# A change to a kernel

A Trainium2 kernel in raw Bass. Each change is traced through the code before it is run; then its result is given, and at the end why.

## The inputs

From the reference program:

~~~python
D_MODEL = 1024
BATCH = 1
SEQ = 2048
DEPTH = 1
GRID_W = 64
FNET_GROUPS = 4
FNET_GROUP_DIM = 128
FNET_WIDTH = FNET_GROUPS * FNET_GROUP_DIM
NA_HEADS = 8
NA_HEAD_DIM = 64
NA_WIDTH = NA_HEADS * NA_HEAD_DIM
NA_ROW_WIN = 8
NA_COL_WIN = 16
RPB_ROWS = 2 * NA_ROW_WIN - 1
RPB_COLS = 2 * NA_COL_WIN - 1
N_BRANCHES = 2
IN_WIDTH = FNET_WIDTH + 3 * NA_WIDTH + N_BRANCHES * D_MODEL
D_FF = 2816
CONV_W = 3
RMS_EPS = 1e-6
kernel_name = "fnet_natten_gated_hybrid_encoder"
_drawn_inputs = setup_inputs
def setup_inputs(seed: int = 0) -> dict:
    key = jax.random.key(seed)
    ks = jax.random.split(key, 16)
    f32 = jnp.float32
    L, D = DEPTH, D_MODEL
    nrm = lambda k, shape, scale: jax.random.normal(k, shape, f32) * scale
    return {
        "x": jax.random.normal(ks[0], (BATCH, SEQ, D), f32),
        "norm1_g": 1.0 + nrm(ks[1], (L, D), 0.05),
        "w_in": nrm(ks[2], (L, D, IN_WIDTH), D ** -0.5),
        "b_gate": nrm(ks[3], (L, N_BRANCHES, D), 0.1),
        "rpb": nrm(ks[4], (L, NA_HEADS, RPB_ROWS, RPB_COLS), 0.5),
        "w_fa": nrm(ks[5], (L, FNET_WIDTH, D), FNET_WIDTH ** -0.5),
        "w_nb": nrm(ks[6], (L, NA_WIDTH, D), NA_WIDTH ** -0.5),
        "w_out": nrm(ks[7], (L, D, D), D ** -0.5),
        "norm2_g": 1.0 + nrm(ks[8], (L, D), 0.05),
        "w_up": nrm(ks[9], (L, D, 2 * D_FF), D ** -0.5),
        "conv_w": nrm(ks[10], (L, CONV_W, 2 * D_FF), CONV_W ** -0.5),
        "conv_b": nrm(ks[11], (L, 2 * D_FF), 0.02),
        "w_down": nrm(ks[12], (L, D_FF, D), D_FF ** -0.5),
        "final_g": 1.0 + nrm(ks[13], (D,), 0.05),
    }
def setup_inputs(seed=0):
    import zlib
    import numpy as np
    out = dict(_drawn_inputs(seed))
    spreads = {}
    factors = {'b_gate': 3.641, 'conv_b': 4.155}
    for name, (base, spread) in spreads.items():
        noise = np.random.default_rng([zlib.crc32(name.encode()), seed]).standard_normal(out[name].shape)
        drawn = base * np.exp(spread * noise) if base else spread * noise
        out[name] = __import__('jax').numpy.asarray(drawn.astype(out[name].dtype))
    for name, factor in factors.items():
        out[name] = (out[name] * factor).astype(out[name].dtype)
    return out
~~~

## The kernel

This version passes the check below. Parts that the changes do not touch are left out, as marked.

~~~python
from contextlib import ExitStack
import numpy as np
import concourse.bass as bass
from concourse import mybir
F32 = mybir.dt.float32
F32R = mybir.dt.float32r
BF16 = mybir.dt.bfloat16
ALU = mybir.AluOpType
ACT = mybir.ActivationFunctionType
AX = mybir.AxisListType
P = 128
D = 1024
SEQ = 2048
KD = D // P
NTOK = SEQ // P
BLK = 512
# ... lines 17 to 20 left out
FNET_W = FNET_GROUPS * FNET_DIM
HEADS, HEAD_DIM = 8, 64
NA_W = HEADS * HEAD_DIM
# ... lines 24 to 26 left out
BANKS = 8
QR, QC = 8, 16
def f32(ap):
    return ap.bitcast(F32)
SPLIT = ((0, 0), (0, 1), (1, 0))
def at_least(engine, sem, value):
    if value > 0:
        engine.wait_ge(sem, value)
class Pool:
    def __init__(self, nc, ctx, tag):
        self.nc, self.ctx, self.tag = nc, ctx, tag
    def sb(self, name, shape, dt=F32):
        return self.ctx.enter_context(self.nc.sbuf_tensor(f"{self.tag}_{name}", shape, dt))
    def banks(self):
        return self.ctx.enter_context(self.nc.psum_tensor(f"{self.tag}_psum", [P, BANKS, BLK], F32))
    def sem(self, name):
        return self.ctx.enter_context(self.nc.semaphore(f"{self.tag}_{name}"))
    def sems(self, name, n):
        return [self.sem(f"{name}{i}") for i in range(n)]
# ... lines 46 to 54 left out
KR, KC = 16, 32
TI, TJ = ROWS // QR, GRID_W // QC
# ... lines 57 to 70 left out
AT_STORES = HEADS // 2 - 1 + TI
# ... lines 72 to 78 left out
def input_phase(nc, const_in, step, steps, low, raw, x, w_in, norm_g, b_gate, eye, rpb, mask, u_out, qT_out, v_out, kT_out, gT_out, gate_w,
                padded, shifted, tables, stored, padded_in):
    RAW, STAGES, XS = 2, 4, 2
    with ExitStack() as ctx:
# ... lines 83 to 86 left out
        wraw = raw[:, 0:RAW * D].rearrange("p (i k q) -> p i k q", i=RAW, k=KD)
        stage = raw[:, RAW * D:RAW * D + STAGES * BLK].rearrange("p (i t) -> p i t", i=STAGES)
        xt = m.sb("xt", [P, XS, D])
# ... lines 90 to 100 left out
        x_in = m.sems("x_in", XS)
# ... lines 102 to 108 left out
        w_in_raw = m.sems("w_in_raw", RAW)
        w_head = m.sem("w_head")
        w_tail = m.sem("w_tail")
        mm_done = m.sem("mm_done")
        evac_done = m.sem("evac_done")
        gate_stored = m.sem("gate_stored")
# ... lines 115 to 138 left out
        def _(sp):
            def load_w(t):
                if t >= RAW:
                    sp.wait_ge(w_tail, t - RAW + 1)
                sp.dma_start(wraw[:, t % RAW], w_in[src_tile[t]]).then_inc(w_in_raw[t % RAW], 16)
# ... lines 144 to 188 left out
            def load_gate(t):
                sp.wait_ge(w_tail, UQVK + t - RAW + 1)
                sp.dma_start(wraw[:, t % RAW], w_in[UQVK + t]).then_inc(w_in_raw[t % RAW], 16)
            def store_gate_w(t):
                sp.wait_ge(w_tail, UQVK + t + 1)
                at_least(sp, gate_stored, 16 * t)
                sp.dma_start(gate_w[t], f32(w[:, :, slot[UQVK + t] - KEPT])).then_inc(gate_stored, 16)
# ... lines 196 to 199 left out
            def table(n):
                j, r, to, at, rows = TABLES[n]
                src = shifted[j].rearrange("h q r c -> h q (r c)")[:, :, at * KC:(at + rows) * KC]
                dst = tables[j, :, r].rearrange("h q r c -> h q (r c)")[:, :, to * KC:(to + rows) * KC]
                sp.dma_start(dst, src).then_inc(padded_in, 16)
# ... lines 205 to 243 left out
            sp.wait_ge(gate_stored, 16 * NS)
            assert n == STORES
        @block.gpsimd
        def _(pool):
            for t in range(UQVK + NG):
                pool.wait_ge(w_head, t + 1)
                nc.gpsimd.tensor_tensor(half(1, t), wraw[:, t % RAW], f32(half(0, t)), ALU.subtract).then_inc(w_tail, 1)
        @block.vector
        def _(dve):
# ... lines 253 to 256 left out
            def head(t):
                dve.wait_ge(w_in_raw[t % RAW], 16 * (t // RAW + 1))
                if free_at[t]:
                    dve.wait_ge(mm_done, free_at[t])
                if UQVK + 2 <= t < UQVK + NS:
                    dve.wait_ge(gate_stored, 16 * (t - UQVK - 1))
                nc.vector.tensor_copy(half(0, t), wraw[:, t % RAW]).then_inc(w_head, 1)
            dve.wait_ge(const_in, 48)
# ... lines 265 to 306 left out
        def _(act):
            act.wait_ge(const_in, 48)
            def evac(n, func, **kw):
                act.wait_ge(mm_done, n + 1)
                if n >= STAGES:
                    act.wait_ge(stored[n % STAGES], 16 * (n // STAGES))
                nc.scalar.activation(stage[:, n % STAGES], ps[:, bank(n)], func, **kw).then_inc(evac_done, 1)
            def stats(t):
                act.wait_ge(x_in[t % XS], 16 * (t // XS + 1))
# ... lines 316 to 321 left out
            def h_heads(t):
                act.wait_ge(x_turned, t + 1)
                for g in range(2):
                    nc.scalar.activation(rows(0, slice(4 * g, 4 * g + 4), t),
                                         ps[:, 2 * (t % 2) + g].rearrange("p (k q) -> p k q", q=P),
                                         ACT.Copy).then_inc(head_done, 1)
# ... lines 328 to 339 left out
            for _ in range(16):
                act.wait_ge(mm_done, n + 1)
                act.wait_ge(stored[n % STAGES], 16 * (n // STAGES))
                nc.scalar.activation(stage[:, n % STAGES].rearrange("p (j b c) -> p j b c", b=QR, c=QC),
                                     ps[:, n % BANKS].rearrange("p (b j c) -> p j b c", b=QR, c=QC)[:, :, ::-1],
                                     ACT.Copy, scale=HEAD_DIM ** -0.5).then_inc(evac_done, 1)
# ... lines 346 to 354 left out
        def _(pe):
            pe.wait_ge(const_in, 48)
# ... lines 357 to 383 left out
            for t in range(NTOK):
# ... lines 385 to 387 left out
                if t == 0:
                    pe.wait_ge(w_tail, 4)
                slab(t, t)
            n = NTOK
            def narrow(t, n):
                pe.wait_ge(w_tail, t + 1)
# ... lines 394 to 398 left out
            pe.wait_ge(w_tail, 12)
# ... lines 400 to 405 left out
            for t in range(NG):
                pe.wait_ge(w_tail, UQVK + t + 1)
# ... lines 408 to 410 left out
def fourier_phase(nc, step, steps, low, raw, qk_in, qT, kT, u, pos_table, chan_table, fnT_out, gate_w, b_gate, gT_out,
                  in_stored, padded_in, stored, gate_stored):
    A = SEQ // P
    CW = 128
# ... lines 415 to 425 left out
    with ExitStack() as ctx:
# ... lines 427 to 430 left out
        st = m.sb("st", [P, A, CW])
# ... lines 432 to 436 left out
        Y = m.sb("Y", [P, 2, A, CW], F32R)
# ... lines 438 to 442 left out
        X = m.sb("X", [P, 2, 2 * XB, 2, P], F32R)
# ... lines 444 to 448 left out
        tab_in, u_in = m.sem("tab_in"), m.sems("u_in", URING)
# ... lines 450 to 453 left out
        gw_in, gate_mm, gate_out = m.sems("gw_in", KEPT), m.sem("gate_mm"), m.sem("gate_out")
# ... lines 455 to 461 left out
        def _(sp):
# ... lines 463 to 465 left out
            def load_u(h):
                if h >= URING:
                    sp.wait_ge(stored, 16 * (h - URING + 1))
                sp.dma_start(ub[:, h % URING], u[h]).then_inc(u_in[h % URING], 16)
            def store_group(g):
                sp.wait_ge(mirror_done, 3 * (g + 1))
                sp.dma_start(fnT_out[g * P:(g + 1) * P, :], flat(g)).then_inc(stored, 16)
# ... lines 473 to 492 left out
            for half in range(2):
                for dst, src in ((qraw, qT), (kraw, kT)):
                    sp.dma_start(dst[half * HEAD_DIM:(half + 1) * HEAD_DIM].rearrange("p r c -> p (r c)"),
                                 src[0:HEAD_DIM, :]).then_inc(qk_in, 16)
# ... lines 497 to 512 left out
        def _(dve):
            V = nc.vector
# ... lines 515 to 524 left out
            def dft16(h):
# ... lines 526 to 550 left out
                V.engine_nop().then_inc(y_ready, 1)
# ... lines 552 to 569 left out
                V.engine_nop().then_inc(y_ready, 1)
# ... lines 571 to 597 left out
        def _(act):
            def tables():
                act.wait_ge(tab_in, 32)
                nc.scalar.activation(ctab[:, 0], craw[:, :], ACT.Copy).then_inc(tab_head, 1)
                nc.scalar.activation(tab[:, 0], traw[:, :], ACT.Copy).then_inc(tab_head, 1)
            def heads(h):
                for e in range(2):
# ... lines 605 to 607 left out
                    nc.scalar.activation(Y[:, 0, e::2], ub[:, h % URING, e::2], ACT.Copy).then_inc(y_head, 1)
            def spectrum(g):
                for j in range(XB):
# ... lines 611 to 614 left out
                    nc.scalar.activation(X[:, 0, 2 * j:2 * j + 2].rearrange("p d r c -> p (d r c)")[:, 0:w],
                                         ps[:, (USES * g + j) % FB, 0:w], ACT.Copy).then_inc(x_head, 1)
            def reals(g):
                for q, (d, w) in enumerate(DS):
# ... lines 619 to 622 left out
                    nc.scalar.activation(real[:, n % 2, 0:w * P], ps[:, (USES * g + XB + 2 * q) % FB, 0:w * P],
                                         ACT.Copy, scale=ORTHO).then_inc(real_done, 1)
            def gates(*units):
                for v in units:
# ... lines 627 to 632 left out
                    act.dma_start(gT_out[t * P:(t + 1) * P, SEQ - BLK:SEQ], sig[:, v % 2]).then_inc(gate_stored, 16)
# ... lines 634 to 660 left out
        def _(pe):
# ... lines 662 to 669 left out
            def gates(*units):
                for v in units:
                    at_least(pe, gw_in[v % KEPT], 16 * (v // KEPT))
                    at_least(pe, gate_out, v - 1)
# ... lines 674 to 719 left out
def fourier_tables():
    A, N = SEQ // P, SEQ
# ... lines 722 to 725 left out
        pos[:, d] = np.concatenate([np.cos(th), -np.sin(th)], 1)
        if 0 < d < 8:
            sign = 1.0 if d == 6 else -1.0
            pos[:, 8 + d] = sign * np.concatenate([np.sin(th), np.cos(th)], 1)
    th = 2 * np.pi * ((b * c) % FNET_DIM) / FNET_DIM
    chan = np.stack([np.cos(th), np.sin(th)], 1)
# ... lines 732 to 739 stand in the diff
    N = HEADS * TILES
    PARTS = 4
    SB, PTB, OB, TB = (0, 1, 2), (3, 4), (5, 6), 7
    with ExitStack() as ctx:
        m = Pool(nc, ctx, "at")
        qraw, kraw = raw_queries(raw)
        size = 2 * SEQ
# ... lines 747 to 760 left out
        v_in, bias_in = m.sems("v_in", 2), [m.sems(f"bias_in{i}_", KINDS) for i in range(2)]
        k_in = m.sem("k_in")
        qk_heads, q_tail, k_tail = (m.sem(x) for x in ("qk_heads", "q_tail", "k_tail"))
# ... lines 764 to 766 left out
        def whole(h):
            return h + 2
# ... lines 769 to 771 left out
        def turn_at(n):
# ... lines 773 to 775 left out
            if pair == HEADS // 2 - 1 and t in (21, 25, 29):
                return pair, (t - 21) // 4
            return None
        block = ctx.enter_context(nc.Block())
        @block.sync
        def _(sp):
            sp.dma_start(ident[:, :], eye).then_inc(const_in, 16)
# ... lines 783 to 790 left out
            def load_raw(h, dst, src, tail, landed):
                sp.wait_ge(tail, whole(h - 1))
                for half in range(2):
                    sp.dma_start(dst[half * HEAD_DIM:(half + 1) * HEAD_DIM].rearrange("p r c -> p (r c)"),
                                 src[h * HEAD_DIM:(h + 1) * HEAD_DIM, :]).then_inc(landed, 16)
            def load(h):
                if h:
                    load_raw(h, qraw, qT, q_tail, qk_in)
                    load_raw(h, kraw, kT, k_tail, k_in)
# ... lines 800 to 805 left out
                load_values(h)
            def store(pair):
                sp.wait_ge(evac, 4 * (pair + 1))
                sp.dma_start(atT_out[pair * P:(pair + 1) * P, :], atT[:, :]).then_inc(stored, 16)
            for h in range(HEADS):
# ... lines 811 to 816 stand in the diff
                sp.wait_ge(evac, 4 * pair + i + 1)
                tokens = slice(i * QR * GRID_W, (i + 1) * QR * GRID_W)
                sp.dma_start(atT_out[pair * P:(pair + 1) * P, tokens],
                             atT[:, i * QR:(i + 1) * QR].rearrange("p r c -> p (r c)")).then_inc(stored, 16)
        @block.gpsimd
        def _(pool):
            G = nc.gpsimd
            up = slice(HEAD_DIM, P)
            for rows, heads in ((slice(0, QR), 3), (slice(QR, ROWS), 2 * PARTS)):
                pool.wait_ge(qk_heads, heads)
                if heads > 3:
                    pool.wait_ge(q_tail, 1)
                G.tensor_tensor(qs[up, 0, rows], qraw[up, rows], f32(qs[up, 0, rows]), ALU.subtract).then_inc(q_tail, 1)
            pool.wait_ge(q_tail, whole(0))
            for h in range(1, HEADS):
                s = h % 2
                pool.wait_ge(qk_heads, 2 * PARTS * h + PARTS)
                if h > 1:
                    pool.wait_ge(k_tail, whole(h - 1))
                G.tensor_tensor(qs[up, s], qraw[up], f32(qs[up, s]), ALU.subtract).then_inc(q_tail, 1)
                pool.wait_ge(qk_heads, 2 * PARTS * (h + 1))
                pool.wait_ge(q_tail, whole(h))
                G.tensor_tensor(kl[:, s], kraw[:, :], f32(kh[:, s]), ALU.subtract).then_inc(k_tail, 1)
        @block.vector
        def _(dve):
            V = nc.vector
# ... lines 843 to 849 left out
            def reduce(n):
# ... lines 851 to 856 left out
                V.tensor_tensor_reduce(out=halves[0], in0=halves[1],
                                       in1=bias_rows(bias[:, h % 2, KIND[j]], KIND[i]), scale=-1.0, scalar=3.0e38,
                                       op0=ALU.add, op1=ALU.min, accum_out=negmax[:, n:n + 1]).then_inc(s_red, 1)
            def copy(n):
# ... lines 861 to 863 left out
                V.tensor_copy(pT[:, n % 3], ps[:, PTB[n % 2]].rearrange("p (k q) -> p k q", k=KT)).then_inc(pT_copied, 1)
            def invert(n):
                dve.wait_ge(p_exp, n + 1)
                V.reciprocal(inverse[:, n:n + 1], total[:, n:n + 1]).then_inc(inverted, 1)
            def first_k_tail(rows, heads):
                dve.wait_ge(qk_heads, heads)
                V.tensor_tensor(kl[:, 0, rows], kraw[:, rows], f32(kh[:, 0, rows]), ALU.subtract).then_inc(k_tail, 1)
# ... lines 871 to 879 left out
        def _(act):
            def qk_head(h, part):
# ... lines 882 to 892 left out
                src = (qraw, kraw)[part // PARTS]
                nc.scalar.activation(dst[:, s, r], src[:, r], ACT.Copy).then_inc(qk_heads, 1)
# ... lines 895 to 900 left out
            def divide(n):
                h, t, _, _ = where(n)
                if n == 0:
                    act.wait_ge(fn_stored, 16 * FNET_GROUPS)
                    act.wait_ge(gate_stored, 16 * 2 * KD)
# ... lines 906 to 913 left out
            def turn(pair, i):
                act.wait_ge(turned, 4 * pair + i + 1)
                if pair and i == 0:
                    act.wait_ge(stored, 16 * pair)
                nc.scalar.activation(
                    atT[:, i * QR:(i + 1) * QR].rearrange("p b (j c) -> p j b c", c=QC),
                    ps[:, TB].rearrange("p (j b c) -> p j b c", b=QR, c=QC)[:, :, ::-1], ACT.Copy).then_inc(evac, 1)
            for part in (PARTS, PARTS + 1, 0, PARTS + 2, PARTS + 3, 1, 2, 3):
                qk_head(0, part)
            for n in range(-4, N + 1):
# ... lines 924 to 928 left out
                if 0 <= n < N:
# ... lines 930 to 932 left out
                    if h + 1 < HEADS and late <= t < late + 2 * PARTS:
                        qk_head(h + 1, t - late)
            turn(HEADS // 2 - 1, TI - 1)
        @block.tensor
        def _(pe):
            def scores(n):
                h, t, i, j = where(n)
                if n == 0:
                    pe.wait_ge(q_tail, 1)
                    pe.wait_ge(k_tail, 1)
                elif t == 0 or n == TJ:
                    pe.wait_ge(q_tail, whole(h))
                    pe.wait_ge(k_tail, whole(h))
# ... lines 946 to 980 left out
            pe.wait_ge(const_in, 48 + 16)
# ... lines 982 to 985 left out
                    transpose(n + 2)
                if n >= 0:
                    values(n)
                    if turn_at(n - 1):
                        turn(*turn_at(n - 1))
# ... lines 991 to 1010 stand in the diff
        turned_sb = m.sb("turned", [P, 1, KD, P])
        square = m.sb("square", [P, D], BF16)
        ident = m.sb("ident", [P, P])
        gain = m.sb("gain", [P, KD])
# ... lines 1015 to 1022 stand in the diff
        out_mm, x2_done, sumsq_done, mean_done, root_done, h2_done = (
            m.sem(s) for s in ("out_mm", "x2_done", "sumsq_done", "mean_done", "root_done", "h2_done"))
        turned, evac = m.sem("turned_mm"), m.sem("evac")
        order, mix_at, out_at = [("mix", 0)], [0], []
        for b in range(NBLK):
            for s in range(KD):
                if s < KD - 1 or b < NBLK - 1:
                    mix_at.append(len(order))
                    order.append(("mix", (s + 1) % KD))
                if b == 0:
                    out_at.append(len(order))
                    order.append(("out", s))
        FIRST = mix_at[KD] + KD % 2 + 1
        def raw_w(n):
# ... lines 1037 to 1042 stand in the diff
            return sum(w_slot(q) == w_slot(n) for q in range(n + 1))
        def loads(b, s):
            return (s < KD - 1 or b < NBLK - 1) + (b == 0)
        block = ctx.enter_context(nc.Block())
        @block.sync
# ... lines 1048 to 1054 stand in the diff
                at_least(sp, w_tail, n - 3 if n < FIRST else n - 1)
                kind, t = order[n]
# ... lines 1057 to 1068 stand in the diff
                sp.wait_ge(mix_tail, NBLK * KD)
                sp.wait_ge(hT_stored, 16 * (NTOK // 2))
# ... lines 1071 to 1082 stand in the diff
                    n = b * KD + s
                    at_least(sp, mix_done, n - 1)
                    for branch in range(2):
                        r = branch * D + s * P
                        sp.dma_start(gate[:, n % 2, branch], gT[r:r + P, b * BLK:(b + 1) * BLK]
                                     ).then_inc(g_in[n % 2], 16)
                    for _ in range(loads(b, s)):
                        if count[0] < len(order):
                            load_w()
                for t in range(TPB):
                    n = b * TPB + t
# ... lines 1094 to 1099 stand in the diff
                        load_a(b + 1, 2 * t + 1)
                    elif t == 1:
# ... lines 1102 to 1108 stand in the diff
                    count[0] += 1
                    kind, t = order[n]
                    pool.wait_ge(w_head, n + 1)
                    dst = w[:, :, t % 2] if kind == "mix" else wo[:, :, :, t]
                    nc.gpsimd.tensor_tensor(dst[:, 1], raw_w(n), f32(dst[:, 0]), ALU.subtract).then_inc(w_tail, 1)
# ... lines 1114 to 1124 stand in the diff
                if b < NBLK - 1:
                    for k in range(KA):
                        a_tails(b + 1, k)
        @block.vector
        def _(dve):
            V = nc.vector
            count = [0]
# ... lines 1132 to 1135 left out
            def w_heads(b, s, number):
                for _ in range(number):
                    n = count[0]
                    count[0] += 1
                    kind, t = order[n]
                    dve.wait_ge(w_in_raw[w_slot(n)], 16 * w_turn(n))
                    if kind == "mix":
                        at_least(dve, branch_mm, 2 * (b * KD + s))
                        dst = w[:, 0, t % 2]
                    else:
                        if t == 0:
                            dve.wait_ge(at_stored, 16 * AT_STORES)
                        dst = wo[:, 0, :, t]
                    V.tensor_copy(dst, raw_w(n)).then_inc(w_head, 1)
            def a_heads(b, k):
# ... lines 1151 to 1157 stand in the diff
                at_least(dve, mix_done, n)
                for branch in range(2):
                    dve.wait_ge(branch_mm, 2 * n + branch + 1)
                    V.tensor_tensor(prod[:, branch], ps[:, 2 * (n % 2) + branch], gate[:, n % 2, branch],
                                    ALU.mult).then_inc(multiplied, 1)
                dve.wait_ge(multiplied, 2 * n + 2)
                at_least(dve, mix_tail, n - 1)
                V.tensor_tensor(mix[:, n % 2], prod[:, 0], prod[:, 1], ALU.add).then_inc(mix_done, 1)
            def mix_tails(n):
                dve.wait_ge(mix_head, n + 1)
                V.tensor_tensor(mixed[:, 1, n % KD], mix[:, n % 2], f32(mixed[:, 0, n % KD]),
                                ALU.subtract).then_inc(mix_tail, 1)
            def finish(b, t):
                n = b * TPB + t
                c = slice(n, n + 1)
                dve.wait_ge(x_in[n % 3], 16 * (n // 3 + 1))
                for half in range(2):
                    dve.wait_ge(out_mm, 2 * n + half + 1)
                    part = xt[:, n % 3, half * HALF:(half + 1) * HALF]
                    V.tensor_tensor(part, ps[:, 4 + half], part, ALU.add).then_inc(x2_done, 1)
                dve.wait_ge(sumsq_done, n + 1)
                V.tensor_scalar(mean[:, c], sumsq[:, c], 1.0 / D, EPS, ALU.mult, ALU.add).then_inc(mean_done, 1)
                dve.wait_ge(root_done, n + 1)
                after(V.reciprocal(rstd[:, c], root[:, c]))
                after(V.tensor_scalar(corr[:, c], rstd[:, c], rstd[:, c], mean[:, c], ALU.mult, ALU.mult))
                after(V.tensor_scalar(scale[:, c], corr[:, c], -0.5, 1.5, ALU.mult, ALU.add))
                after(V.tensor_tensor(rstd[:, c], rstd[:, c], scale[:, c], ALU.mult))
# ... lines 1185 to 1195 stand in the diff
                mix_tails(b * KD + KD - 1)
                for t in range(TPB):
                    finish(b, t)
                    if b < NBLK - 1:
                        a_heads(b + 1, 2 * t)
# ... lines 1201 to 1207 stand in the diff
                    act.wait_ge(out_mm, 2 * TPB * (n // KD))
                nc.scalar.activation(mixed[:, 0, n % KD], mix[:, n % 2], ACT.Copy).then_inc(mix_head, 1)
            def stats(n):
                act.wait_ge(x2_done, 2 * n + 2)
                at_least(act, sumsq_done, n)
                nc.scalar.activation(square[:, :], xt[:, n % 3], ACT.Square,
                                     accum_out=sumsq[:, n:n + 1]).then_inc(sumsq_done, 1)
                act.dma_start(x2_out[n * P:(n + 1) * P, :], xt[:, n % 3]).then_inc(x2_stored[n % 3], 16)
                act.wait_ge(mean_done, n + 1)
                nc.scalar.activation(root[:, n:n + 1], mean[:, n:n + 1], ACT.Sqrt).then_inc(root_done, 1)
            def spill(n):
                act.wait_ge(turned, n + 1)
                if n:
                    act.wait_ge(hT_stored, 16 * n)
                for k in range(KD):
                    nc.scalar.activation(turned_sb[:, 0, k], ps[:, 6 + k // 4, (k % 4) * P:(k % 4 + 1) * P], ACT.Copy,
                                         scale=gain[:, k:k + 1]).then_inc(evac, 1)
# ... lines 1225 to 1230 stand in the diff
                    if b and s == 1:
                        spill(b * TPB - 1)
                for t in range(TPB):
                    stats(b * TPB + t)
                    if t:
                        spill(b * TPB + t - 1)
            spill(NTOK - 1)
        @block.tensor
        def _(pe):
            def branches(b, s):
                n = b * KD + s
                pe.wait_ge(w_tail, mix_at[n] + 1)
                for branch in range(2):
                    at_least(pe, multiplied, 2 * (n - 2) + branch + 1)
                    ks = range(branch * KA // 2, (branch + 1) * KA // 2)
                    for k in ks:
                        if s == 0:
                            pe.wait_ge(a_tail, b * KA + k + 1)
                        for a, c in SPLIT:
                            last = nc.tensor.matmul(ps[:, 2 * (n % 2) + branch], w[:, a, s % 2, k], act_s[:, c, k],
# ... lines 1251 to 1253 left out
            def output(b, t):
                n = b * TPB + t
                for half in range(2):
                    at_least(pe, x2_done, 2 * (n - 1) + half + 1)
                    if n == 0:
                        pe.wait_ge(w_tail, out_at[(half + 1) * SPH - 1] + 1)
# ... lines 1260 to 1268 left out
            def turn(n):
                pe.wait_ge(h2_done, n + 1)
                at_least(pe, evac, KD * n)
# ... lines 1272 to 1275 left out
            pe.wait_ge(const_in, 64 + 32)
# ... lines 1277 to 1286 left out
def conv_ffn_phase(nc, const_in, step, steps, x2, hT, w_up, w_down, conv, final_g, hid_d, split_d, out,
                   front, x2_stored, hT_stored, raw_in):
    FK = D_FF // P
    UP = 2 * FK
    PAIRS = FK // 2
    PASSES = 2
    HT = SEQ // PASSES
    KH = KD // 2
    PASS = FK * PASSES
    PER = 7
    UPI = PER * PASS
    MADE = PER * FK
    RING = 4
    HALF = D // 2
    TH = NTOK // 2
    SA, RA, RB = 6, 4, 4
    LAST = PASS - 1
    VAL, GATE = 0, 1
    PREP = 28
    with ExitStack() as ctx:
        m = Pool(nc, ctx, "ff")
        w = m.sb("w", [P, RING, 2, BLK], F32R)
# ... lines 1309 to 1317 stand in the diff
            u = Pool(nc, up, "ff")
            fs = u.sb("fs", [P, KH, BLK])
            with ExitStack() as first:
                wraw = Pool(nc, first, "ff").sb("wraw", [P, 2, PER, BLK])
            again = u.sb("again", [P, PER, 2, BLK], F32R)
# ... lines 1323 to 1336 left out
        w_raw, summed, w_head, w_tail, used = (
            m.sems("w_raw", 2), m.sem("summed"), m.sem("w_head"), m.sem("w_tail"), m.sem("used"))
        split_stored, again_in = m.sems("split_stored", RING), m.sems("again_in", PER)
# ... lines 1340 to 1342 left out
        hid_stored, fix_stored = m.sems("hid_stored", 2), m.sem("fix_stored")
        a_head, a_tail, step_used, bank_done, evicted = (
            m.sem(s) for s in ("a_head", "a_tail", "step_used", "bank_done", "evicted"))
        y_in = m.sem("y_in")
        sumsq_done, mean_done, root_done, y_done, stored = (
            m.sem(s) for s in ("sumsq_done", "mean_done", "root_done", "y_done", "stored"))
# ... lines 1349 to 1358 left out
        X, Y, V, Z, P2, P4, P3 = range(7)
# ... lines 1360 to 1369 left out
        def raws(p, k):
            if p == 0 and k >= 2:
                return early[:, 4 * (k - 2):4 * (k - 2) + 4]
            return st[:, 4 * (k % 2):4 * (k % 2) + 4]
        def raw_d(p, k):
            return st[:, k] if p else early_d[:, k]
        def source(p, i):
# ... lines 1377 to 1384 left out
            return st[:, 4 + k] if p else raws(0, k)[:, 2]
# ... lines 1386 to 1405 left out
        a_in, a_base = raw_in, (48 * PASSES,) * RA
# ... lines 1407 to 1413 left out
        def wait_a(engine, q):
            engine.wait_ge(a_in[q % RA], loaded(q, 0, a_base))
# ... lines 1416 to 1440 left out
        def _(sp):
            def load_pair(n):
                j = n % FK
                if n >= 2:
                    sp.wait_ge(w_tail, PER * (n - 1))
                for kh in range(2):
                    src = w_up[2 * j:2 * j + 2, :, kh * BLK:(kh + 1) * BLK].rearrange("r p c -> p r c")
                    sp.dma_start(wraw[:, n % 2, 4 * kh:4 * kh + 2], src).then_inc(w_raw[n % 2], 16)
            def load_a(p, k):
# ... lines 1450 to 1454 left out
                for s, (kh, blk) in enumerate(((0, 0), (0, 1), (1, 1))):
                    r, t = (KH * kh + k) * P, p * HT + blk * BLK
                    sp.dma_start(dst[:, s], hT[r:r + P, t:t + BLK]).then_inc(raw_in[k], 16)
# ... lines 1458 to 1464 left out
            def store_split(i):
                sp.wait_ge(w_tail, i + 1)
                sp.dma_start(split_d[i], f32(w[:, i % RING])).then_inc(split_stored[i % RING], 16)
            def load_split(i):
# ... lines 1469 to 1471 left out
                else:
                    sp.wait_ge(w_tail, MADE if s >= 3 else MADE - PER)
# ... lines 1474 to 1479 left out
            def load_raw(q):
                p, k = divmod(q, KD2)
                if q >= RA:
                    sp.wait_ge(a_tail, q - RA + 1)
                    sp.wait_ge(w_tail, MADE + q - RB + 1)
# ... lines 1485 to 1493 left out
                for n, (th, kh) in enumerate(pieces(q, 0)):
                    r = (KD2 * kh + k) * P
                    sp.dma_start(a_raw(q)[:, n], hid_d[r:r + P, th * HT:(th + 1) * HT]).then_inc(a_in[q % RA], 16)
                for n, (kh, ch) in enumerate(pieces(q, 1)):
                    r = KD2 * kh + k
                    src = w_down[ch * PAIRS + r // 2][:, r % 2 * HALF:(r % 2 + 1) * HALF]
                    sp.dma_start(b_raw(q)[:, n], src).then_inc(b_in[q % RB], 16)
# ... lines 1501 to 1516 left out
            def store_y(n):
                sp.wait_ge(y_done, n + 1)
                sp.dma_start(out[n * P:(n + 1) * P, :], y[:, n]).then_inc(stored, 16)
# ... lines 1520 to 1522 left out
            sp.dma_start(param[:, 0:UP], conv).then_inc(const_in, 16)
# ... lines 1524 to 1563 left out
            for q in range(2, NQ):
                load_raw(q)
                if q == 4:
                    sp.wait_ge(used, UPI)
                    every = bass.AP(final_g.tensor, final_g.offset, [[0, P], [1, D]])
                    sp.dma_start(gain[:, :], every).then_inc(const_in, 16)
# ... lines 1570 to 1583 left out
            sp.wait_ge(stored, 16 * NTOK)
# ... lines 1585 to 1589 left out
        def split_out(i, part):
            whole = w[:, i % RING, part]
# ... lines 1592 to 1595 left out
        def _(pool):
            def w_tails(i):
                pool.wait_ge(w_head, i + 1)
                nc.gpsimd.tensor_tensor(split_out(i, 1), parts(i), f32(split_out(i, 0)), ALU.subtract).then_inc(w_tail, 1)
# ... lines 1600 to 1605 left out
            pool.wait_ge(w_tail, PER)
# ... lines 1607 to 1612 left out
            for q in range(NQ):
                i = MADE + q
                pool.wait_ge(w_head, i + 1)
                nc.gpsimd.tensor_tensor(w[:, i % RING, 1], b_raw(q)[:, 0], f32(w[:, i % RING, 0]),
                                        ALU.subtract).then_inc(w_tail, 1)
        @block.vector
        def _(dve):
# ... lines 1620 to 1624 left out
            def sums(n):
                raw = wraw[:, n % 2]
# ... lines 1627 to 1633 left out
                T.tensor_tensor(raw[:, 6], raw[:, 4], raw[:, 3], ALU.subtract).then_inc(summed, 1)
            def combine(p, k):
                a, b, d, e = (raws(p, k)[:, s] for s in range(4))
                dve.wait_ge(raw_in[k], 48 * (p + 1))
# ... lines 1638 to 1659 left out
            def u_three(n):
                dve.wait_ge(p_mm, 3 * n + 3)
                dve.wait_ge(u_done, 7 * n + 1)
                T.tensor_tensor(c[:, n % 2, GATE, 0:BLK], c[:, n % 2, VAL, BLK:], bank(n, V), ALU.add).then_inc(u_done, 1)
# ... lines 1664 to 1697 left out
            def first_w_tail(i):
                dve.wait_ge(w_head, i + 1)
                T.tensor_tensor(split_out(i, 1), parts(i), f32(split_out(i, 0)), ALU.subtract).then_inc(w_tail, 1)
            def product(n):
                dve.wait_ge(silu_done, n + 1)
                dve.wait_ge(conv_done, 2 * n + 2)
                T.tensor_tensor(c[:, n % 2, VAL], val, gate, ALU.mult).then_inc(prod_done, 1)
# ... lines 1705 to 1712 left out
            def hid_tail(q):
                dve.wait_ge(a_head, q + 1)
                T.tensor_tensor(hid[:, q % SA, 1], a_raw(q)[:, 0], f32(hid[:, q % SA, 0]),
                                ALU.subtract).then_inc(a_tail, 1)
# ... lines 1717 to 1738 left out
            def normalise(n):
                s = slice(n, n + 1)
                if n == 0:
                    dve.wait_ge(const_in, 96 + 32)
# ... lines 1743 to 1762 left out
            dve.wait_ge(const_in, 96 + 16)
# ... lines 1764 to 1837 left out
        def _(act):
            def w_heads(i):
                act.wait_ge(summed, i // PER + 1)
                at_least(act, used, i - RING + 1)
                if i >= RING:
                    act.wait_ge(split_stored[i % RING], 16 * (i // RING))
                nc.scalar.activation(split_out(i, 0), parts(i), ACT.Copy).then_inc(w_head, 1)
            def hid_head(q):
# ... lines 1846 to 1853 left out
                nc.scalar.activation(hid[:, q % SA, 0], a_raw(q)[:, 0], ACT.Copy).then_inc(a_head, 1)
            def down_head(q):
# ... lines 1856 to 1865 left out
                nc.scalar.activation(w[:, i % RING, 0], b_raw(q)[:, 0], ACT.Copy).then_inc(w_head, 1)
# ... lines 1867 to 1871 left out
            def heads(p, first, last):
                for i in range(first, last):
# ... lines 1874 to 1884 left out
                    nc.scalar.activation(place(i)[:, 0], source(p, i), ACT.Copy).then_inc(c_head, 1)
            def first_product(n):
# ... lines 1887 to 1889 left out
                nc.scalar.activation(c[:, n % 2, VAL, 0:BLK], bank(n, X), ACT.Copy).then_inc(first_in, 1)
# ... lines 1891 to 1896 left out
            def silu(n):
                act.wait_ge(conv_done, 2 * n + 1)
                nc.scalar.activation(gate, gate, ACT.Silu).then_inc(silu_done, 1)
# ... lines 1900 to 1906 left out
            for k in range(KH):
                w_heads(k)
                if k == 2:
                    for s in range(3):
                        act.wait_ge(x2_stored[s], 16 * len(range(s, NTOK, 3)))
                    act.wait_ge(hT_stored, 16 * NTOK)
                heads(0, 4 * k, 4 * k + 4)
            act.wait_ge(const_in, 96 + 16)
# ... lines 1915 to 1957 left out
        def _(pe):
# ... lines 1959 to 1965 left out
            def four(n, k):
# ... lines 1967 to 1970 left out
                else:
                    pe.wait_ge(w_tail, i + 1)
# ... lines 1973 to 1985 left out
            def second(n, s):
# ... lines 1987 to 1990 left out
                else:
                    pe.wait_ge(w_tail, i + 1)
# ... lines 1993 to 2008 left out
            def down(p):
# ... lines 2010 to 2014 left out
                for ks in groups:
                    pe.wait_ge(a_tail, p * KD2 + ks[-1] + 1)
                    pe.wait_ge(w_tail, MADE + p * KD2 + ks[-1] + 1)
# ... lines 2018 to 2038 left out
def encoder_layer(nc, x, w_in, norm1_g, b_gate, rpb, w_mix, w_out, norm2_g, w_up, w_down, conv, final_g,
# ... lines 2040 to 2042 left out
    u, v = scratch("u", FNET_GROUPS, P, NTOK, FNET_DIM), scratch("v", HEADS, 4 * GRID_W, ROWS // 4, HEAD_DIM)
    qT, kT = scratch("qT", NA_W, SEQ), scratch("kT", NA_W, SEQ)
    gT = scratch("gT", 2 * D, SEQ)
    fnT, atT = scratch("fnT", FNET_W, SEQ), scratch("atT", NA_W, SEQ)
    x2, hT = scratch("x2", SEQ, D), scratch("hT", D, SEQ)
    padded = scratch("padded", 2, HEADS, REL_R, REL_C)
    shifted = scratch("shifted", KINDS, HEADS, QC, REL_R, KC)
    tables = scratch("tables", KINDS, HEADS, QR, QC, TAB_R, KC)
    hidden = scratch("hidden", D_FF, SEQ)
    split = scratch("split", 7 * (D_FF // P), P, 2, BLK)
    gate_w = scratch("gate_w", 2 * KD, P, 2, KD, P)
    with ExitStack() as outer:
        const_in = Pool(nc, outer, "in").sem("const_in")
        step, steps = Pool(nc, outer, "in").sem("step"), [0]
        qk_in = Pool(nc, outer, "at").sem("qk_in")
# ... lines 2058 to 2077 stand in the diff
    return w.reshape(KD, P, -1, P).transpose(2, 1, 0, 3)
def kernel(x, norm1_g, w_in, b_gate, rpb, w_fa, w_nb, w_out, norm2_g, w_up, conv_w, conv_b, w_down, final_g):
    import concourse.bacc as _bacc
    from concourse.bass_utils import run_bass_kernel_spmd as _run
    x, norm1_g, w_in, b_gate, rpb, w_fa, w_nb, w_out, norm2_g, w_up, conv_w, conv_b, w_down, final_g = (
        np.asarray(a) for a in (x, norm1_g, w_in, b_gate, rpb, w_fa, w_nb, w_out, norm2_g, w_up, conv_w, conv_b,
# ... lines 2084 to 2086 left out
    layout = {
        "x": x.reshape(SEQ, D),
        "w_in": column_tiles(w_in[0]),
# ... lines 2090 to 2092 left out
        "w_mix": column_tiles(np.concatenate([w_fa[0], w_nb[0]], axis=0)),
# ... lines 2094 to 2109 left out
    args.append(nc.dram_tensor("out_0_dram", (SEQ, D), F32, kind="ExternalOutput").ap())
# ... lines 2111 to 2113 left out
~~~

## The check

Each version is built for the chip and then run in the instruction-level simulator with its race detector on. The run must end, and the outputs must be finite and agree with the reference within bounds. A version can fail by a data race, a semaphore race, a deadlock, NaN or inf, wrong values, a read of memory that it has not written, or a refusal by the build. The simulator fills memory that was never written with NaN and refuses most reads of bytes that still belong to an earlier tile.

## Change 1, to the kernel above

~~~diff
--- before.py
+++ after.py
@@ -732,8 +732,11 @@
     return pos.astype(np.float32), chan.astype(np.float32)
 def window_mask():
     return np.full((P, 2 * HEADS * REL_R * REL_C // P), NEG, np.float32)
+def mixer_raws(raw):
+    return (raw[:, 0:4 * BLK].rearrange("p (i q) -> p i q", i=4),
+            raw[:, 4 * BLK:8 * BLK].rearrange("p (i k q) -> p i k q", i=2, k=KD))
 def attention_phase(nc, const_in, low, raw, qk_in, qT, kT, v, tables, eye, atT_out,
-                    fn_stored, gate_stored, stored):
+                    fn_stored, gate_stored, stored, fnT, w_mix, mo_w_in, mo_a_in):
     KT = KR * KC // P
     VG = ROWS // 4
     TILES = TI * TJ
@@ -811,6 +814,13 @@
                 load(h)
                 if h >= 4 and h % 2 == 0:
                     store((h - 4) // 2)
+            sp.wait_ge(q_tail, whole(HEADS - 1))
+            sp.wait_ge(k_tail, whole(HEADS - 1))
+            araw, wraw = mixer_raws(raw)
+            sp.dma_start(wraw[:, 0], w_mix[0]).then_inc(mo_w_in[0], 16)
+            for k in range(4):
+                sp.dma_start(araw[:, k], fnT[k * P:(k + 1) * P, 0:BLK]).then_inc(mo_a_in[k], 16)
+            sp.dma_start(wraw[:, 1], w_mix[1]).then_inc(mo_w_in[1], 16)
             pair = HEADS // 2 - 1
             store(pair - 1)
             for i in range(TI):
@@ -991,20 +1001,19 @@
             turn(HEADS // 2 - 1, TI - 1)
 def mixer_output_phase(nc, const_in, step, steps, x, fnT, atT, gT, w_mix, w_out, norm_g, eye, x2_out, hT_out,
                        front, x2_stored, hT_stored, raw_in,
-                       at_stored):
+                       at_stored, w_in_raw, a_in):
     KA = (FNET_W + NA_W) // P
     HALF = D // 2
     SPH = HALF // P
     with ExitStack() as ctx:
         m = Pool(nc, ctx, "mo")
-        araw = front[:, 0:4 * BLK].rearrange("p (i q) -> p i q", i=4)
-        wraw = front[:, 4 * BLK:8 * BLK].rearrange("p (i k q) -> p i k q", i=2, k=KD)
-        gate = front[:, 8 * BLK:12 * BLK].rearrange("p (i b q) -> p i b q", i=2, b=2)
-        prod = front[:, 12 * BLK:14 * BLK].rearrange("p (i q) -> p i q", i=2)
-        mix = front[:, 14 * BLK:16 * BLK].rearrange("p (i q) -> p i q", i=2)
+        araw, wraw = mixer_raws(front[0])
+        gate = front[1][:, 0:4 * BLK].rearrange("p (i b q) -> p i b q", i=2, b=2)
+        prod = front[1][:, 4 * BLK:6 * BLK].rearrange("p (i q) -> p i q", i=2)
+        mix = front[1][:, 6 * BLK:8 * BLK].rearrange("p (i q) -> p i q", i=2)
         act_s = m.sb("act", [P, 2, KA, BLK], F32R)
+        w = m.sb("w", [P, 2, 2, KA, P], F32R)
         mixed = m.sb("mixed", [P, 2, KD, BLK], F32R)
-        w = m.sb("w", [P, 2, 2, KA, P], F32R)
         wo = m.sb("wo", [P, 2, KD, KD, P], F32R)
         xt = m.sb("xt", [P, 3, D])
         h2 = m.sb("h2", [P, 2, D])
@@ -1015,8 +1024,7 @@
         sumsq, mean, root, rstd, corr, scale = (
             m.sb(s, [P, NTOK]) for s in ("sumsq", "mean", "root", "rstd", "corr", "scale"))
         ps = m.banks()
-        a_in, w_in_raw, g_in, x_in = (
-            m.sems("a_in", 4), m.sems("w_in", 4), m.sems("g_in", 2), m.sems("x_in", 3))
+        g_in, x_in = m.sems("g_in", 2), m.sems("x_in", 3)
         a_head, a_tail, w_head, w_tail = (m.sem(s) for s in ("a_head", "a_tail", "w_head", "w_tail"))
         branch_mm, multiplied, mix_done, mix_head, mix_tail = (
             m.sem(s) for s in ("branch_mm", "multiplied", "mix_done", "mix_head", "mix_tail"))
@@ -1037,6 +1045,10 @@
             if n < FIRST and n % 4 >= 2:
                 return h2[:, n % 2].rearrange("p (k q) -> p k q", q=P)
             return wraw[:, n % 2]
+        def raw_a(n):
+            if 4 <= n < KA:
+                return xt[:, (n - 4) // 2, n % 2 * BLK:(n % 2 + 1) * BLK]
+            return araw[:, n % 4]
         def w_slot(n):
             return n % 4 if n < FIRST else n % 2
         def w_turn(n):
@@ -1048,7 +1060,7 @@
         def _(sp):
             sp.dma_start(ident[:, :], eye).then_inc(const_in, 16)
             sp.dma_start(gain[:, :], norm_g).then_inc(const_in, 16)
-            count = [0]
+            count = [2]
             def load_w():
                 n = count[0]
                 count[0] += 1
@@ -1057,12 +1069,11 @@
                 sp.dma_start(raw_w(n), (w_mix if kind == "mix" else w_out)[t]).then_inc(w_in_raw[w_slot(n)], 16)
             def load_a(b, k):
                 n = b * KA + k
-                at_least(sp, a_tail, n - 3)
-                if n == KA // 2:
-                    sp.wait_ge(at_stored, 16 * AT_STORES)
+                if n >= KA:
+                    sp.wait_ge(a_tail, n - 3)
                 src = fnT if k < KA // 2 else atT
                 r = (k % (KA // 2)) * P
-                sp.dma_start(araw[:, n % 4], src[r:r + P, b * BLK:(b + 1) * BLK]).then_inc(a_in[n % 4], 16)
+                sp.dma_start(raw_a(n), src[r:r + P, b * BLK:(b + 1) * BLK]).then_inc(a_in[n % 4], 16)
             def load_quadrants():
                 sp.wait_ge(a_tail, NBLK * KA)
                 sp.wait_ge(w_tail, len(order))
@@ -1071,12 +1082,12 @@
                 for k in range(KD // 2):
                     for i, (half, blk) in enumerate(((0, 0), (0, 1), (1, 1))):
                         r = (KD // 2 * half + k) * P
-                        sp.dma_start(front[:, (4 * k + i) * BLK:(4 * k + i + 1) * BLK],
+                        c = 4 * (k % 2) + i
+                        sp.dma_start(front[k // 2][:, c * BLK:(c + 1) * BLK],
                                      hT_out[r:r + P, blk * BLK:(blk + 1) * BLK]).then_inc(raw_in[k], 16)
-            load_w()
-            for k in range(KA):
+            sp.wait_ge(at_stored, 16 * AT_STORES)
+            for k in range(KA // 2, KA):
                 load_a(0, k)
-            load_w()
             load_w()
             for b in range(NBLK):
                 for s in range(KD):
@@ -1094,6 +1105,8 @@
                     at_least(sp, h2_done, n - 2)
                     if n >= 3:
                         sp.wait_ge(x2_stored[n % 3], 16 * (n // 3))
+                    else:
+                        sp.wait_ge(a_tail, KA)
                     sp.dma_start(xt[:, n % 3], x[n * P:(n + 1) * P, :]).then_inc(x_in[n % 3], 16)
                     if b < NBLK - 1:
                         load_a(b + 1, 2 * t)
@@ -1102,7 +1115,7 @@
                         load_quadrants()
         @block.gpsimd
         def _(pool):
-            count = [0]
+            count = [1]
             def w_tails(number):
                 for _ in range(number):
                     n = count[0]
@@ -1114,11 +1127,8 @@
             def a_tails(b, k):
                 n = b * KA + k
                 pool.wait_ge(a_head, n + 1)
-                nc.gpsimd.tensor_tensor(act_s[:, 1, k], araw[:, n % 4], f32(act_s[:, 0, k]),
+                nc.gpsimd.tensor_tensor(act_s[:, 1, k], raw_a(n), f32(act_s[:, 0, k]),
                                         ALU.subtract).then_inc(a_tail, 1)
-            w_tails(1)
-            for k in range(KA):
-                a_tails(0, k)
             for b in range(NBLK):
                 for s in range(KD):
                     w_tails(loads(b, s))
@@ -1151,7 +1161,10 @@
                 n = b * KA + k
                 dve.wait_ge(a_in[n % 4], 16 * (n // 4 + 1))
                 at_least(dve, branch_mm, 2 * KD * b)
-                V.tensor_copy(act_s[:, 0, k], araw[:, n % 4]).then_inc(a_head, 1)
+                V.tensor_copy(act_s[:, 0, k], raw_a(n)).then_inc(a_head, 1)
+            def first_a_tail(k):
+                dve.wait_ge(a_head, k + 1)
+                V.tensor_tensor(act_s[:, 1, k], raw_a(k), f32(act_s[:, 0, k]), ALU.subtract).then_inc(a_tail, 1)
             def gated(b, s):
                 n = b * KD + s
                 dve.wait_ge(g_in[n % 2], 32 * (n // 2 + 1))
@@ -1185,11 +1198,14 @@
                 at_least(dve, turned, n - 1)
                 V.tensor_scalar(h2[:, n % 2], xt[:, n % 3], rstd[:, c], None, ALU.mult).then_inc(h2_done, 1)
             w_heads(0, 0, 1)
+            count[0] += 1
+            dve.wait_ge(w_head, 1)
+            V.tensor_tensor(w[:, 1, 0], raw_w(0), f32(w[:, 0, 0]), ALU.subtract).then_inc(w_tail, 1)
             for k in range(KA):
-                a_heads(0, k)
+                first_a_tail(k)
             for b in range(NBLK):
                 for s in range(KD):
-                    w_heads(b, s, loads(b, s))
+                    w_heads(b, s, loads(b, s) - (b == s == 0))
                     gated(b, s)
                     if s:
                         mix_tails(b * KD + s - 1)
@@ -1201,7 +1217,9 @@
                         a_heads(b + 1, 2 * t + 1)
         @block.scalar
         def _(act):
-            act.wait_ge(const_in, 64 + 32)
+            def first_a_head(k):
+                act.wait_ge(a_in[k % 4], 16 * (k // 4 + 1))
+                nc.scalar.activation(act_s[:, 0, k], raw_a(k), ACT.Copy).then_inc(a_head, 1)
             def mix_heads(n):
                 act.wait_ge(mix_done, n + 1)
                 if n >= KD:
@@ -1225,6 +1243,14 @@
                 act.wait_ge(evac, KD * (n + 1))
                 act.dma_start(hT_out.rearrange("(k p) t -> p k t", p=P)[:, :, n * P:(n + 1) * P],
                               turned_sb[:, 0]).then_inc(hT_stored, 16)
+            for k in range(KA // 2):
+                first_a_head(k)
+            act.wait_ge(w_in_raw[1], 16)
+            act.wait_ge(w_head, 1)
+            nc.scalar.activation(w[:, 0, 1], raw_w(1), ACT.Copy).then_inc(w_head, 1)
+            for k in range(KA // 2, KA):
+                first_a_head(k)
+            act.wait_ge(const_in, 64 + 32)
             for b in range(NBLK):
                 for s in range(KD):
                     mix_heads(b * KD + s)
@@ -1309,9 +1335,9 @@
         param = m.sb("param", [P, 64, 4])
         edge = m.sb("edge", [P, 4, 64])
         edge_p, edge_c, edge_n, fix = (edge[:, i, 0:n] for i, n in enumerate((UP, UP, UP, FK)))
-        st = front[:, 0:8 * BLK].rearrange("p (i q) -> p i q", i=8)
-        a_near = front[:, 0:8 * BLK].rearrange("p (i n t) -> p i n t", i=2, n=2)
-        c = front[:, 8 * BLK:16 * BLK].rearrange("p (s r t) -> p s r t", s=2, r=2)
+        st = front[0].rearrange("p (i q) -> p i q", i=8)
+        a_near = front[0].rearrange("p (i n t) -> p i n t", i=2, n=2)
+        c = front[1].rearrange("p (s r t) -> p s r t", s=2, r=2)
         vg = m.sb("vg", [P, 2, HT])
         val, gate = vg[:, 0], vg[:, 1]
         with ExitStack() as up:
@@ -2058,20 +2084,21 @@
         in_stored, padded_in = Pool(nc, outer, "in").sems("stored", 4), Pool(nc, outer, "in").sem("padded_in")
         fn_stored, gate_stored = Pool(nc, outer, "ft").sem("stored"), Pool(nc, outer, "ft").sem("gate_stored")
         at_stored = Pool(nc, outer, "at").sem("stored")
+        raw = Pool(nc, outer, "in").sb("raw", [P, 2 * SEQ])
+        mo_w_in, mo_a_in = Pool(nc, outer, "mo").sems("w_in", 4), Pool(nc, outer, "mo").sems("a_in", 4)
         with ExitStack() as ctx:
             low = Pool(nc, ctx, "in").sb("low", [P, LOW], F32R)
-            raw = Pool(nc, ctx, "in").sb("raw", [P, 2 * SEQ])
             input_phase(nc, const_in, step, steps, low, raw, x, w_in, norm1_g, b_gate, eye, rpb, mask, u, qT, v, kT, gT,
                         gate_w, padded, shifted, tables, in_stored, padded_in)
             fourier_phase(nc, step, steps, low, raw, qk_in, qT, kT, u, pos_table, chan_table, fnT, gate_w, b_gate, gT,
                           in_stored, padded_in, fn_stored, gate_stored)
             attention_phase(nc, const_in, low, raw, qk_in, qT, kT, v, tables, eye, atT,
-                            fn_stored, gate_stored, at_stored)
-        front = Pool(nc, outer, "mo").sb("front", [P, 16 * BLK])
+                            fn_stored, gate_stored, at_stored, fnT, w_mix, mo_w_in, mo_a_in)
+        front = (raw, Pool(nc, outer, "mo").sb("front", [P, 8 * BLK]))
         x2_stored, hT_stored = Pool(nc, outer, "mo").sems("x2_stored", 3), Pool(nc, outer, "mo").sem("hT_stored")
         raw_in = Pool(nc, outer, "ff").sems("raw_in", KD // 2)
         mixer_output_phase(nc, const_in, step, steps, x, fnT, atT, gT, w_mix, w_out, norm2_g, eye, x2, hT,
-                           front, x2_stored, hT_stored, raw_in, at_stored)
+                           front, x2_stored, hT_stored, raw_in, at_stored, mo_w_in, mo_a_in)
         conv_ffn_phase(nc, const_in, step, steps, x2, hT, w_up, w_down, conv, final_g, hidden, split, out,
                        front, x2_stored, hT_stored, raw_in)
 def column_tiles(w):
~~~

### Trace

1. The diff, in order.
- `mixer_raws(raw)`: views of columns 0:4·BLK (4 activation slots) and 4·BLK:8·BLK (2 weight slots).
- Attention SP: after `q_tail`/`k_tail` waits, loads w_mix[0], fnT blocks 0 to 3 and w_mix[1]; increments `mo_w_in[0..1]` and `mo_a_in[0..3]`.
- Mixer buffers: `front` becomes a pair of 8·BLK tensors; `w` moves before `mixed`; `a_in` and `w_in_raw` come from outside.
- `raw_a`: blocks 4 to 7 land in `xt`.
- Mixer SP: count starts at 2; `load_a` loses its `a_tail` wait for n < KA; `at_stored` moves ahead of loads 4 to 7; `load_quadrants` is re-indexed; x loads 0 to 2 wait `a_tail` KA.
- Pool: count starts at 1; first weight tail and first block's activation tails removed.
- DVE: `first_a_tail`, plus the tail of weight 0.
- ACT: `first_a_head`, plus the head of weight 1; the `const_in` wait moves later.
- conv_ffn: `st`, `a_near`, `c` re-viewed. Encoder: `raw` and the semaphores move to `outer`.

2. Shapes. `raw` is [P, 2·SEQ] = 4096 columns, and 8·BLK = 4096, so `mixer_raws` fits exactly: 4·512 and 2·8·128 = 2048 each. `front[1]` holds 4+2+2 = 8 BLK. In `load_quadrants`, k=3 gives `front[1]`, c = 4+i ≤ 6, matching the old slot 4·3+i = 8+c. `st` over `front[0]` and `c` over `front[1]` keep the old indices. Late phases hold 16+16 KiB where `front` held 32 KiB, so space does not grow there.

3. Is `raw` free when attention SP overwrites it? `whole(7)` = 9. `q_tail` gets two increments for head 0 and one for each of heads 1 to 7: 9. Pool's final K tail waits `qk_heads` 2·4·8 = 64, so every ACT read of `qraw` and `kraw` is over, and the tails that read raw are counted by the two waits. This closes.

4. Is fnT written? SP has no new `fn_stored` wait, but ACT waits `fn_stored, 16 * FNET_GROUPS` in `divide(0)`, and the printed loop calls `qk_head(h + 1, ...)` during head `h`. Heads for h=7 follow divide(0) on ACT, and the tails that SP waits for follow them. This closes by that chain.

5. Weight indices. `order[0]` is ("mix",0) and `order[1]` ("mix",1). `raw_w(0)` and `raw_w(1)` are `wraw[:, 0]` and `wraw[:, 1]`, where SP loads them. `w_slot` 0 and 1, turn 1, value 16 agree. SP continues from n=2, DVE from n=2 after its skip with loads(0,0)−1 = 1 head, Pool from n=1. Load n=4 reuses `w_in_raw[0]` behind `w_tail` n−3 = 1; n=5 behind `w_tail` 2.

6. Who increments `w_head`? DVE gives 1; ACT waits `act.wait_ge(w_head, 1)` and gives 2; DVE's n=2 head comes after `first_a_tail(7)`, which needs `a_head` 8, which ACT gives after its weight head. The values 1, 2, 3 are ordered.

7. Who increments `w_tail`? Previously Pool alone. Now DVE does weight 0:
`dve.wait_ge(w_head, 1)` then `V.tensor_tensor(w[:, 1, 0], ...).then_inc(w_tail, 1)`.
Pool starts at n=1: `pool.wait_ge(w_head, n + 1)` = 2, then a subtract with `.then_inc(w_tail, 1)`. Is Pool's first increment ordered after DVE's? Pool needs `w_head` 2, from ACT's head of weight 1. ACT needs `a_in[0..3]` at 16, `w_in_raw[1]` at 16 and `w_head` 1. `w_head` 1 comes from DVE's head, not its tail. From `w_head` 1, two chains run apart: DVE tail 0, and ACT head 1 then Pool tail 1. No line joins them.

8. Who waits on the ambiguous value? PE's `branches(0,0)` has `pe.wait_ge(w_tail, mix_at[n] + 1)` = 1, and matmuls read `w[:, 1, 0]`, the slice of DVE's tail. Pool's increment for weight 1 can meet that 1. SP's `at_least(sp, w_tail, n - 3 ...)` at n=4 is also met by either, and it then overwrites `wraw[:, 0]`, which DVE's tail may still read. PE's data is sheltered by the later `a_tail` wait, since DVE runs `first_a_tail` after its tail, but the `w_tail` wait itself stays ambiguous. Comparable hand-overs elsewhere carry a guard: `pool.wait_ge(q_tail, whole(0))` in attention and `pool.wait_ge(w_tail, PER)` in conv_ffn. Here Pool has no such wait. The suspicion stands.

9. `a_in`: blocks 0 to 3 put 16 on `a_in[0..3]`; blocks 4 to 7 put a second 16 on the same four. ACT's `first_a_head(0)` waits `a_in[0]` ≥ 16. Does anything keep load 4 back until that wait is met? The old line `at_least(sp, a_tail, n - 3)` gave `a_tail` 1 for n=4. The new one applies only for `n >= KA` = 8. What remains is `sp.wait_ge(at_stored, 16 * AT_STORES)`, which counts attention's stores, not the prefetches. The Trainium skill's DMA page says two DMAs in flight on one semaphore can together fill a count before the earlier has landed, and that completion is not FIFO per issuing engine. Without an order between them, 16 on `a_in[0]` could be, for example, 10 increments of load 0 and 6 of load 4. ACT would then read `araw[:, 0]` part-filled. This is a possible second fault of the same kind, unless the `at_stored` wait orders these.

10. `a_tail`: DVE gives 1 to 8; Pool's first is block 1's, behind `a_head` 9, which DVE issues after its own eight tails. Ordered. The `xt` reuse is closed for n < 3 by `sp.wait_ge(a_tail, KA)`.

11. Early writes over attention's memory. DVE now writes `w[:, 0, 0]` and `w[:, 1, 0]` early in the mixer, possibly while SP's last attention stores are still in flight. Whether those bytes overlap live attention buffers depends on `LOW` and the left-out allocations, so it cannot be settled. ACT's writes into `act_s` follow its last `turn`.

12. New operands: ACT Copy from fp32 to F32R in SBUF and VectorE subtract on SBUF are forms already used by these engines. No cyclic wait appears: SP's prefetch waits only on tails that precede it, and the `at_stored` stores do not need the mixer.

13. Weighing: one wait, `w_tail` ≥ 1, can be met by increments from unordered sources; for `a_in[k]` ≥ 16 this is only suspected. The `w_tail` ordering is missing in the code regardless of schedule, so a semaphore race is the expected first report; a data race on `wraw[:, 0]` is its possible companion, and wrong values are less likely under ordinary timing.

Verdict before the run: it fails with a semaphore race (chance of passing: 8 in 100).

### Result

The version failed with a semaphore race.

~~~text
SemaphoreRace: Pool (I-10380) increments semaphore 195:mo_w_tail from 1 to 2 and is not ordered after PE (I-11741)'s wait for it >= 1, which can be met by DVE (I-10510) (incremented it to 1) and also by this update: on hardware the wait may pass after either.
~~~

## Trying a fix

Steps 7 and 8 found this: Pool's I-10380 raises `mo_w_tail` to 2 unordered against PE's wait for 1 and DVE's increment I-10510, so Pool must first wait for 1. Step 9's doubt on `a_in` gets the matching wait on SP before loads 4 to 7.

~~~diff
--- before.py
+++ after.py
@@ -1072,4 +1072,6 @@
                 if n >= KA:
                     sp.wait_ge(a_tail, n - 3)
+                else:
+                    sp.wait_ge(a_in[n % 4], 16)
                 src = fnT if k < KA // 2 else atT
                 r = (k % (KA // 2)) * P
@@ -1117,4 +1119,5 @@
         def _(pool):
             count = [1]
+            pool.wait_ge(w_tail, 1)
             def w_tails(number):
                 for _ in range(number):
~~~

Each later increment now follows the increments that the lower wait counted. DVE reaches `w_tail` 1 without Pool, and SP's four prefetches are already issued, so neither wait can close a cycle. No count or allocation changes. The remaining risk is step 11: DVE's early writes to `w` may overlap attention buffers whose placement is left out. Chance of passing: 85 in 100.

The patched version passed the check.

The run confirms that the patched version passes the check; it was not run on a chip. `pool.wait_ge(w_tail, 1)` cures the reported race. The `a_in` hunk was never tested alone, so no run shows that the check needed it. With it, SP issues each of loads 4 to 7 only once the earlier load on its semaphore has landed. The risk named from step 11 raised no report.

## Why change 1 failed

For a wait for at least a count, an increment that it did not count is safe when it is ordered after the wait or after the increments counted; here it was neither. In the kernel before, all the mixer's `w_tail` increments came from Pool, in its own order.

For a chip it is unclear. PE's later `a_tail` wait comes after DVE's tail. SP's wait for 1 before load 4 could pass early and let it overwrite `wraw[:, 0]` under DVE's read, but only if ACT and Pool outran DVE; not run.

The trace in hindsight. Step 7 decided it, and step 8 names the PE wait in the message.

Step 8 is false in one example: "Comparable hand-overs elsewhere carry a guard: `pool.wait_ge(q_tail, whole(0))`". `whole(0)` is 2, and both those increments are Pool's own printed subtracts, so that is no hand-over.

Steps 9 and 13 put `a_in` beside `w_tail`. The message names only `w_tail`, and the patched version orders both at once, so no run shown tells whether the check would have objected to `a_in`. Step 4 leans on a left-out call order, and step 11 on left-out allocations, as it says.

To carry over. When the first of a series of semaphore increments moves to another engine, check, for each wait on that semaphore, that every increment it does not count is ordered after the wait or after the increments it counts, directly or through other semaphores. Waiting only for something that the moved work also waited for gives neither order.
